# A change to a kernel

A Trainium2 kernel in raw Bass. Each change is traced through the code before it is run; then its result is given, and at the end why.

## The inputs

From the reference program:

~~~python
D_MODEL = 1024
BATCH = 1
SEQ = 256
DEPTH = 1
A_HEADS = 8
A_HEAD_DIM = 128
IDX_HEADS = 8
IDX_DIM = 64
TOPK_MAX = 256
Q_BLOCK = 128
REL_BUCKETS = 32
REL_MAX_DIST = 128
B_HEADS = 8
B_HEAD_DIM = D_MODEL // B_HEADS
B_CHUNK = 64
C_HEADS = 4
C_QK_DIM = 256
C_V_DIM = 512
C_CHUNK = 128
N_GROUPS = 4
EXPERTS_PER_GROUP = 8
N_EXPERTS = N_GROUPS * EXPERTS_PER_GROUP
EXPERT_TOPK = 2
D_EXPERT = 512
EPS = 1e-6
A_WIDTH = A_HEADS * A_HEAD_DIM
B_WIDTH = B_HEADS * B_HEAD_DIM
C_QK_WIDTH = C_HEADS * C_QK_DIM
C_V_WIDTH = C_HEADS * C_V_DIM
IN_SPLITS = (A_WIDTH, A_WIDTH, A_WIDTH, IDX_HEADS * IDX_DIM, IDX_DIM, IDX_HEADS,
             B_WIDTH, B_WIDTH, B_WIDTH, B_WIDTH,
             C_QK_WIDTH, C_QK_WIDTH, C_V_WIDTH, C_V_WIDTH,
             D_MODEL, D_MODEL, D_MODEL)
N_IN = sum(IN_SPLITS)
DEPTH_2 = 2
N_A = DEPTH_2 // 2
N_B = DEPTH_2 - N_A
D_FF = ((8 * D_MODEL // 3 + 127) // 128) * 128
FFN_RES_SCALE = 0.5
D_A = 2 * D_MODEL
CHUNK = 128
SGU_GROUPS = 8
def setup_inputs(seed=0):
    out = dict(first_inputs(seed))
    for name, value in second_inputs(seed + 1).items():
        if name != "x":
            out[name + "_2"] = value
    return out
def setup_inputs(seed=0):
    import zlib
    import numpy as np
    out = dict(_drawn_inputs(seed))
    spreads = {}
    factors = {'norm2_g': 2.765,
     'hgrn_norm_g': 4.145,
     'router_group_b': 64.0,
     'router_expert_b': 8.0,
     'ffn_norm_2': 3.866,
     'mix_norm_2': 3.916,
     'a_ln_g_2': 33.074,
     'a_ln_b_2': 32.238,
     'a_b_s_2': 4.81,
     'kv_norm_2': 20.349,
     'final_norm_2': 8.328}
    for name, (base, spread) in spreads.items():
        noise = np.random.default_rng([zlib.crc32(name.encode()), seed]).standard_normal(out[name].shape)
        drawn = base * np.exp(spread * noise) if base else spread * noise
        out[name] = jnp.asarray(drawn.astype(out[name].dtype))
    for name, factor in factors.items():
        out[name] = (out[name] * factor).astype(out[name].dtype)
    return out
~~~

## The kernel

This version passes the check below. Parts that the changes do not touch are left out, as marked.

~~~python
from contextlib import ExitStack
import numpy as np
import concourse.bass as bass
from concourse import mybir
F32 = mybir.dt.float32
F32R = mybir.dt.float32r
U32 = mybir.dt.uint32
I32 = mybir.dt.int32
ALU = mybir.AluOpType
ACT = mybir.ActivationFunctionType
AX = mybir.AxisListType.X
NR = 5
NH = 4
# ... lines 14 to 38 left out
class Waits:
    def __init__(self, e, at, dry):
        self.e, self.at, self.dry, self.past = e, at, dry, {}
    def wait_ge(self, *key):
        if key not in self.at:
            assert self.dry, key
            return
        s, v = self.at[key]
        if self.past.get(id(s), 0) < v:
            self.past[id(s)] = v
            self.e.wait_ge(s.sem, v)
# ... lines 50 to 64 left out
class Load:
    def __init__(self, n, slot, prev, dst, src, release=None):
        self.n, self.slot, self.prev, self.dst, self.src, self.release = n, slot, prev, dst, src, release
        self.succ, self.final, self.raw, self.after = None, None, None, None
        if prev:
            prev.succ = self
class Piece:
    def __init__(self, seq, load, view, n, ada=None, **info):
# ... lines 73 to 75 left out
        self.end, self.name, self.kind = info.get("end", False), info.get("name"), info.get("kind")
        self.width = info.get("width", 512)
        self.after = None
# ... lines 79 to 83 left out
    if len(shape) == 3:
        return z.rearrange("p (a b) -> p a b", a=shape[1])
    return z.rearrange("p (a b c) -> p a b c", a=shape[1], b=shape[2])
def rv(ap):
    return ap.bitcast(F32R)
def v256(ap):
    return ap.rearrange("p (c n) -> p c n", n=256)
def build(nc, a, out, scr):
    with ExitStack() as ctx:
        base = (nc.sbuf_base + 31) // 32 * 32
        placed = [0]
        def mem(off, n):
            placed[0] += 1
            return nc.alloc_sbuf_tensor_at(f"m{placed[0]}", [128, n], F32, offset=base + 4 * off)[:, :]
        def hl(offh, offl, n):
            return rv(v256(mem(offh, n))), rv(v256(mem(offl, n)))
        bank = [ctx.enter_context(nc.psum_tensor(f"bank{i}", [128, 512], F32)) for i in range(8)]
        signals, at, prefix = {}, {}, [""]
        def then_inc(ins, name, *keys, by=1):
            name = prefix[0] + name
            if name not in signals:
                signals[name] = Signal(ctx.enter_context(nc.semaphore(name)))
            s = signals[name]
            s.n += by
            for k in keys:
# ... lines 109 to 116 stand in the diff
        x = mem(22304, 2048).rearrange("p (t n) -> p t n", t=2)
        small = mem(24352, 512)
        KX = mem(53120, 36)
        for i, o in enumerate((31264, 24864, 45600, 48688)):
            slots["ex", i] = mem(o, 2048)
        for i in range(2):
            slots["ex", 9 + i] = mem(53184 + 2048 * i, 2048)
        for i in range(2):
            slots["over", i] = mem((26912, 35360)[i], 2048)
        slots["ex", 4] = mem(18432 + C_LV, 2048)
        for i in range(4):
            slots["ex", 5 + i] = mem(10240 + 2048 * i, 2048)
        for i, o in enumerate((37408, 39456, 41504, 43552, 28960)):
            slots["pre", i] = mem(o, 2048)
        for i in range(8):
            slots["ada", i] = mem(35360 + 2048 * i, 2048)
# ... lines 133 to 139 stand in the diff
        def tiny(n):
            o = top[0]
            top[0] += n
            assert top[0] <= 512
            return small[:, o:o + n]
        plan, G = [], {}
        tails, counts = {}, {}
        loads, XL, OL = [], {}, {}
        def load(dst, src, slot=None, release=None):
            if slot is None:
                kind, n = "raw", NR
                c = counts.get(kind, 0)
                counts[kind] = c + 1
                slot = (kind, c % n)
            ld = Load(len(loads), slot, tails.get(slot), dst, src, release)
            ld.raw = slots[slot]
            tails[slot] = ld
            loads.append(ld)
            return ld
        def plan_gemm1(name, W, kc, col0, ncols, width=512):
            G[name] = []
            per = 2048 // width
            for g in range(ncols // width):
                c = col0 + g * width
                for k0 in range(0, kc, per):
                    n = min(per, kc - k0)
                    ld = load(lambda r, n=n: r[:, 0:n * width].rearrange("p (k n) -> p k n", n=width),
                              W[k0 * 128:(k0 + n) * 128, c:c + width].rearrange("(k p) n -> p k n", p=128))
                    hn = per // 2
                    for q in range(0, n, hn):
                        m = min(hn, n - q)
                        G[name].append(Piece(plan, ld, ld.raw[:, q * width:(q + m) * width], m * width, name=name, g=g,
                                             k=k0 + q, m=m, width=width, end=k0 + q + m == kc))
        def plan_gemm2(name, W, kc, cols, evenodd=False):
            G[name] = []
            for g, c in enumerate(cols):
                for k0 in range(0, kc, 8):
                    ld = load(lambda r: r[:, 0:2048].rearrange("p (k n) -> p k n", n=256),
                              W[k0 * 128:(k0 + 8) * 128, c:c + 256].rearrange("(k p) n -> p k n", p=128))
                    for b in range(2):
                        v = ld.raw.rearrange("p (k n) -> p k n", n=256)
                        v = v[:, :, b:256:2] if evenodd else v[:, :, 128 * b:128 * b + 128]
                        G[name].append(Piece(plan, ld, v, 1024, name=name, g=g, b=b, k=k0,
                                             end=k0 + 8 == kc and (kc > 8 or b == 1)))
        def plan_ada(g, q, slot=None):
            ld = load(lambda r: r.rearrange("p (k n) -> p k n", n=512),
                      a["ada_w"][0][q * 512:(q + 1) * 512, g * 512:(g + 1) * 512].rearrange("(k p) n -> p k n", p=128), slot)
            G["ada", g, q] = [Piece(plan, ld, ld.raw.rearrange("p (k n) -> p k n", n=512), 2048, ada=(g, q))]
        def plan_branch(name, gcol, W, kc, adas):
            for i in range(4):
                plan_gemm2(f"{name}g{i}", win, 8, [gcol + 256 * i])
                plan_gemm2(f"{name}w{i}", W, kc, [256 * i])
                plan_ada(*adas[i])
        def expert_src(e, s):
# ... lines 194 to 200 stand in the diff
                    XL["set", q, s] = [load(lambda r: r, expert_src(4 * q + j, s), order.pop(0), ("exu", q, s))
                                       for j in range(4)]
            assert not order
        def plan_overflow():
            for e in range(32):
                for s in range(6):
                    OL[e, s] = load(lambda r: r, expert_src(e, s), ("over", s % 2), ("ovu", e, s))
        def plan_ffn(n):
            i, j = n // 2, n % 2
            w1, w2 = a["ffn_w_in_2"][i, j], a["ffn_w_out_2"][i, j]
            for p in range(12):
                if p < 11:
                    plan_gemm2(f"f{n}g{p}", w1, 8, [256 * p])
                    plan_gemm2(f"f{n}u{p}", w1, 8, [2816 + 256 * p])
                if p:
                    G[f"f{n}o{p - 1}"] = []
                    ld = load(lambda r: r.rearrange("p (k n) -> p k n", n=1024),
                              w2[256 * (p - 1):256 * p, :].rearrange("(k p) n -> p k n", p=128))
                    for q in range(2):
                        G[f"f{n}o{p - 1}"].append(Piece(plan, ld, ld.raw[:, 1024 * q:1024 * q + 1024], 1024, k=q))
        win = a["w_in"][0]
        def plan_first():
            G["first"] = []
            def quarter(name, col, c4, g):
                i = counts.get("half", 0)
                c = col + 256 * g
                ld = load(lambda r: r.rearrange("p (k n) -> p k n", k=2),
                          win[256 * c4:256 * c4 + 256, c:c + 512].rearrange("(k p) n -> p k n", p=128), ("half", i % 10))
                counts["half"], counts["raw"] = i + 1, 1
                tails["raw", i % 10 // 2] = ld
                G["first"].append(Piece(plan, ld, ld.raw.rearrange("p (k n) -> p k n", k=2), 1024, name=name, g=g, k=2 * c4,
                                        m=2, end=c4 == 3))
            def rows(name, col, half, g):
# ... lines 234 to 236 left out
                v = ld.raw.rearrange("p (k n) -> p k n", k=4)
                for i in range(2):
                    G["first"].append(Piece(plan, ld, v[:, :, 256 * i:256 * i + 256], 1024, name=name, g=g + i, k=4 * half,
                                            m=4, end=half == 1))
            for c4 in range(4):
                for s in range(2):
# ... lines 243 to 245 left out
                    G["shift", s, c4] = [Piece(plan, ld, ld.raw.rearrange("p (k n) -> p k n", n=256), 2048, ada=("shift", s))]
# ... lines 247 to 257 left out
        w3 = ld.raw[:, 0:576].rearrange("p (k n) -> p k n", n=72)
# ... lines 259 to 272 left out
        plan_branch("C", GC, a["w_branch_c"][0], 16, later[12:16])
        plan_gemm1("wo", a["w_out"][0], 8, 0, 1024)
        plan_experts()
        plan_overflow()
        counts["raw"] = 0
# ... lines 278 to 290 left out
        for half in range(2):
# ... lines 292 to 294 left out
            for q in range(2):
                for g in range(2):
                    G["bo"].append(Piece(plan, two[g], two[g].raw[:, 1024 * q:1024 * q + 1024], 1024, name="bo", g=g,
                                         k=4 * half + 2 * q, m=2, end=half == 1 and q == 1))
        plan_ffn(3)
        s, had = 0, [None] * NH
        for p in plan:
            p.before = None
            if p.ada is None:
                p.slot = s % NH
                p.H, p.L = hs[p.slot][:, 0:p.n], ls[p.slot][:, 0:p.n]
                p.before, had[p.slot] = had[p.slot], p
                s += 1
        last_wo, first_ffn = G["wo"][-1].j, G["f0g0"][0].j
        for p in plan[first_ffn:first_ffn + NH]:
            p.after = ("exu", 7, 2)
        def skey(p, what):
            return (what, p.j)
# ... lines 313 to 323 left out
               (36640, 36640, 35360, 35360, 43552, 43552, 44064, 44064))}
        shR, part32, csW = mem(51744, 512), tiny(4), mem(52256, 256).rearrange("p (k n) -> p k n", n=32)
        where = {3: 16, 4: 24}
        gt1, gt2 = mem(47664, 1024), mem(52096, 1024)
        n1j, n1D, n1F, n1G = mem(25248, 1024), mem(32288, 256), v256(mem(33312, 2048)), mem(32544, 512)
        hT = hl(27168, 29216, 2048)
        bf, bk, bq, bi = mem(24864, 2048), mem(31264, 2048), mem(33312, 2048), mem(35360, 2048)
        iq, ik, iw = mem(37408, 1024), mem(26912, 256), mem(38432, 16)
        ob = mem(38448, 2048)
        hg = [mem(40496 + 1024 * i, 1024) for i in range(4)]
        hgA = mem(44592, 1536).rearrange("p (g n) -> p g n", g=4)
        aq, ak, av = mem(46128, 2048), mem(48176, 2048), mem(50224, 2048)
        cq, ck, cv = mem(24864, 2048), mem(31264, 2048), mem(40496, 4096)
        aM, aU, aO, aB = mem(33312, 2048), mem(52272, 384), mem(52656, 384), tiny(8)
        iwT = mem(52656, 256)[64:72]
        aW, aR = mem(35360, 384), mem(35744, 1024)
        aWk = [aW[:, 0:128], aW[:, 128:384]]
        rot = mem(36768, 512)
        obj, oa = mem(40496, 2048), mem(35744, 2048)
        aE, aP = [mem(o, 384) for o in (37792, 44592, 44976)], [mem(o, 384) for o in (45360, 45744, 52272)]
        bgs = mem(33312, 512)
        mg = mem(33312, 2048)
        oaT = hl(44592, 46640, 2048)
        oc = mem(48688, 4096)
        cA, cJ = mem(35360, 768), mem(36128, 512)
        gs = {"A": mem(37152, 512), "B": mem(44064, 512), "C": mem(43552, 512)}
# ... lines 350 to 361 stand in the diff
        GW = mem(51760, 128).rearrange("p (t n) -> p t n", t=2)
        rk = mem(51888, 64)
        Sx = mem(33312, 2048).rearrange("p (t n) -> p t n", t=2)
        def ST(q):
            return rv(Sx[:, :, 128 * q:128 * q + 128])
        XG = mem(35360, 8192).rearrange("p (q k n) -> p q k n", q=NQ, k=8)
        parts_of = [(0, 1), (1, 4), (4, 8)]
        part_with = [0, 1, 1, 1, 2, 2, 2, 2]
        sg, hgx = mem(21504, 512), mem(44064, 512)
        eT = [mem(44576, 512), mem(45088, 512)]
        y = [mem(47664, 1024), mem(50736, 1024)]
        fin = [rv(mem(28960 + 512 * i, 512)) for i in range(4)]
        oX = v256(mem(37408, 2048))
        osg, ohg, oT = [[mem(39456 + 1024 * i + 512 * t, 512) for t in range(2)] for i in range(3)]
        oD, oG, of = mem(21504, 256), mem(21760, 64), osg[0]
        fg = [mem(42528, 1024), mem(43552, 1024)]
        nD, fj = mem(19456, 256), mem(19712, 1024)
        fgain = tiny(8)
        class Norm:
            def __init__(self, name, gain, src, ready, oT=35360, row=None):
                self.name, self.gain, self.src, self.ready = name, gain, src, ready
                self.sq, self.ss, self.half = tiny(4), tiny(2), tiny(2)
                both = mem(oT, 4096)
                self.T = rv(v256(both[:, 0:2048])), rv(v256(both[:, 2048:4096]))
                self.both = rv(both.rearrange("p (h c n) -> p c h n", h=2, c=8))
                self.row = row is not None and mem(row, 256)
# ... lines 388 to 399 left out
        kvT = hl(39456, 41504, 2048)
        fbuf = []
        for n in range(4):
            o = 24864 if n else 39456
            fbuf.append([rv(v256(mem(o + 512 * i, 512))) for i in range(4)] + [mem(o + 2048, 512), mem(o + 2560, 512), mem(o + 3072, 512)])
# ... lines 405 to 407 left out
        sT = hl(39456, 43552, 4096)
# ... lines 409 to 411 left out
        osT = hl(39456, 41504, 2048)
# ... lines 413 to 428 left out
        adas = {"A": later[0:4], "B": later[8:12], "C": later[12:16]}
        def reach(p):
            return min(last_wo + 1 if p.j <= last_wo else len(plan), p.j + NH)
# ... lines 432 to 455 left out
        def tensor(e, w):
# ... lines 457 to 471 left out
            def quads(o, s, m, first=True, last=True):
                for i in range(0, 128, 32):
                    ins = e.matmul(o[i:i + 32], s[:, i:i + 32], m, start=first, stop=last, skip_group_check=True)
                return ins
            def used(ins, p, *keys):
                then_inc(ins, "used", skey(p, "used"),
                         *[("full", k) for k in keys])
            def three(o, s, m, first, last, skip=False):
                e.matmul(o, s[0], m[0], start=first, stop=False, skip_group_check=skip)
# ... lines 481 to 488 left out
            def gemm1(name, X, ready, at=None):
                o = {}
                for p in walk(name):
# ... lines 492 to 494 left out
                    w.wait_ge(*skey(p, "L"))
# ... lines 496 to 504 left out
                    used(ins, p, *([(name, p.g, t) for t in range(2)] if p.end else []))
            def gemm2(name, X, ready, kc=8, at="m", mid=None):
                o = {}
                for p in walk(name):
                    w.wait_ge(*skey(p, "L"))
# ... lines 510 to 523 left out
                    used(ins, p, *([(name, p.g, p.b) if kc > 8 else (name, p.g)] if p.end else []))
            def gemm2_wide(name, N):
                for p in walk(name):
                    w.wait_ge(*skey(p, "L"))
# ... lines 528 to 534 left out
                    used(ins, p, (name, p.b))
# ... lines 536 to 589 left out
            def first():
                o = {}
                for n, p in enumerate(walk("first")):
                    keys = [(p.name, g) for g in groups(p)]
                    w.wait_ge(*skey(p, "L"))
                    if p.k == 0:
                        for j, key in enumerate(keys):
                            o[key] = take(4 + j if n == 2 else "m", *key)
                    step = 256 * len(keys)
                    for j, key in enumerate(keys):
                        if j and n in (1, 4, 7):
                            shift_rows(1, n // 3 + 1)
                        for b in range(2):
                            for i in range(p.m):
                                k = p.k + i
                                w.wait_ge(*h_ready(k))
                                ins = three(o[key][:, 256 * b:256 * b + 256], parts(p, step * i + 256 * j + 128 * b, 128),
                                            (hT[0][:, k, :], hT[1][:, k, :]), k == 0 and b == 0, k == 7, True)
                    used(ins, p, *(keys if p.end else []))
                    if n in (0, 3, 6):
                        shift_rows(0, n // 3 + 1)
                    if n in (1, 4, 7):
                        shift_columns(n // 3 + 1)
# ... lines 613 to 752 left out
            def branch(name, XT, ready, kc):
                for i in range(4):
                    if name == "C" and i == 2:
# ... lines 756 to 765 left out
            def warm(n, b=None):
                for _ in range(n):
                    e.matmul(bank[where_is["wo", 0, 1] if b is None else b][:, 0:128], K(C_ID), K(C_ONE), start=True, stop=True)
# ... lines 769 to 799 left out
            def router(g, b, ts=(0, 1)):
                for t in ts:
                    w.wait_ge("taken", ("r", g, t))
                    w.wait_ge("rWg")
                    for c in range(4):
                        ins = quads(b[t][:, 0:36], rF[g][:, c, 128 * t:128 * t + 128], rWg[:, 4 * g + c, :],
# ... lines 806 to 808 left out
            def w_out():
                o, lg = {}, {}
                def step(p, t):
                    for i in range(p.m):
                        k = p.k + i
                        w.wait_ge("mgL", k // 2)
                        if k == 0:
                            o[t] = take("m", "wo", p.g, t)
                        rows = slice(128 * t, 128 * t + 128)
                        ins = three(o[t][:, :], (mgT[0][:, k, rows], mgT[1][:, k, rows]), parts(p, 512 * i, 512),
# ... lines 819 to 821 left out
                for p in walk("wo"):
                    w.wait_ge(*skey(p, "L"))
                    if p.k < 4:
                        for t in range(2):
                            ins = step(p, t)
                        used(ins, p)
# ... lines 828 to 834 left out
                    for t in range(2):
                        for h in held:
                            ins = step(h, t)
                            if t:
                                used(ins, h, *([("wo", p.g, 1)] if h is p else []))
                        if t == 0:
                            full(ins, "wo", p.g, 0)
# ... lines 842 to 851 left out
            def route():
# ... lines 853 to 856 left out
                full(quads(b[:, 32:64], K(C_ONE), GW[:, 0, 0:32], first=False), "rank")
                b = take(2, "sum")
                quads(b[:, 0:32], K(C_ONE), GW[:, 0, 0:32], last=False)
                full(quads(b[:, 0:32], K(C_ONE), GW[:, 1, 0:32], first=False), "sum")
# ... lines 861 to 876 left out
            def up(q, s, b):
                for i in range(4):
                    k = 4 * (s % 2) + i
                    w.wait_ge("XG", part_with[q], k)
                    for j, ld in enumerate(XL["set", q, s]):
                        w.wait_ge("ld", ld.n)
                        ins = e.matmul(b[32 * j:32 * j + 32, :], XG[:, q, k, 32 * j:32 * j + 32], ld.raw[:, 512 * i:512 * i + 512],
                                       start=k == 0, stop=k == 7, skip_group_check=True)
                then_inc(ins, "ex_used", ("exu", q, s), ("full", ("eu", q, s // 2)))
            def down(q, s, b):
                for i in range(2):
                    c = 2 * (s - 4) + i
                    w.wait_ge("taken", ("et", q))
                    for n in range(2):
                        for j, ld in enumerate(XL["set", q, s]):
                            w.wait_ge(*(("ld", ld.n, i) if (q, s) == (NQ - 1, 5) else ("ld", ld.n)))
                            ins = e.matmul(b[n][32 * j:32 * j + 32, :], eT[q % 2][:, 128 * c + 32 * j:128 * c + 32 * j + 32],
                                           ld.raw[:, 1024 * i + 512 * n:1024 * i + 512 * n + 512], start=c == 0, stop=c == 3,
# ... lines 895 to 958 left out
            def overflow():
# ... lines 960 to 967 left out
                for ex in range(32):
                    for kind in range(2):
                        b = [take(2 * kind + t, "og", ex, kind, t) for t in range(2)]
                        for h in range(2):
                            ld = OL[ex, 2 * kind + h]
                            w.wait_ge("ld", ld.n)
                            for i in range(4):
                                k = 4 * h + i
                                w.wait_ge("taken", ("oX", k))
                                for t in range(2):
                                    ins = e.matmul(b[t][:, :], oX[:, k, 128 * t:128 * t + 128],
                                                   ld.raw[:, 512 * i:512 * i + 512], start=k == 0, stop=k == 7)
                            then_inc(ins, "used", ("ovu", ex, 2 * kind + h), *[("full", ("og", ex, kind, t)) for t in range(2)])
                    for t in range(2):
                        w.wait_ge("taken", ("og", ex, 1, t))
                        b = take(t, "ot", ex, t)
                        for c in range(4):
                            ins = e.transpose(b[:, 128 * c:128 * c + 128], ohg[t][:, c:512:4], K(C_ID))
                        full(ins, "ot", ex, t)
                    for h in range(2):
                        ld = OL[ex, 4 + h]
                        w.wait_ge("ld", ld.n)
                        for i in range(2):
                            c = 2 * h + i
                            for t in range(2):
                                w.wait_ge("taken", ("ot", ex, t))
                                for n in range(2):
                                    ins = e.matmul(acc_[2 * t + n][:, :], oT[t][:, 128 * c:128 * c + 128],
                                                   ld.raw[:, 1024 * i + 512 * n:1024 * i + 512 * n + 512],
                                                   start=ex == 0 and c == 0, stop=ex == 31 and c == 3, skip_group_check=True)
                        then_inc(ins, "used", ("ovu", ex, 4 + h), *([("full", ("oy", i)) for i in range(4)] if ex == 31 else []))
# ... lines 999 to 1014 left out
            def ffn(n, then=None):
                N, fb = nf[n], fbuf[n]
                def outs(c):
                    for p in walk(f"f{n}o{c}"):
                        w.wait_ge(*skey(p, "L"))
# ... lines 1020 to 1026 left out
                        used(ins, p, *([("fo", n, c)] if p.k == 1 else []))
# ... lines 1028 to 1032 left out
                def last_outs():
                    held = list(walk(f"f{n}o10"))
                    for q in range(2):
                        for t in range(2):
                            for p in held:
                                w.wait_ge(*skey(p, "L"))
                                w.wait_ge("fL", n, 10)
                                ins = out(10, p, t, q)
                                if q and t:
                                    used(ins, p, *([("fa", n, 3)] if p.k else []))
# ... lines 1043 to 1046 left out
                def first():
                    held = {z: list(walk(f"f{n}{z}0")) for z in "gu"}
                    o = {}
                    for part in range(2):
                        for z in "gu":
                            for p in held[z]:
                                w.wait_ge(*skey(p, "L"))
                                if part == 0 and p.b == 0:
                                    o[z] = take((4 if z == "g" else 6) if n else "m", p.name, 0)
                                for k in range(4 * part, 4 * part + 4):
                                    w.wait_ge(N.name, k // 2)
                                    ins = three(o[z][:, 256 * p.b:256 * p.b + 256], parts(p, 128 * k, 128),
                                                (N.T[0][:, k, :], N.T[1][:, k, :]), k == 0 and p.b == 0, k == 7, True)
                                if part:
                                    used(ins, p, *([(p.name, 0)] if p.b else []))
                            if part == 0 and z == "g" and n:
                                enter(N, 1)
                            if part == 0 and z == "u" and n == 0:
                                scatter(NQ - 1)
                    if n:
                        row(N, 5)
                for c in range(12):
                    if c == 0:
                        first()
# ... lines 1071 to 1120 left out
            def stick():
                def sums(j, first):
                    b = [take(first + i, "sc", j, i) for i in range(3)]
# ... lines 1124 to 1154 left out
            def values_in():
                b = take(7, "vv", 0)
                for p in walk("vv"):
                    w.wait_ge(*skey(p, "L"))
# ... lines 1159 to 1167 left out
                    used(ins, p, *([("vv", 0)] if p.end else []))
            def attention_out():
                o = {}
                for p in walk("bo"):
                    w.wait_ge(*skey(p, "L"))
# ... lines 1173 to 1186 left out
                    used(ins, p, *([("bo", p.g, t) for t in range(2)] if p.end else []))
# ... lines 1188 to 1210 left out
            first()
# ... lines 1212 to 1219 left out
            for p in walk("ik"):
                w.wait_ge(*skey(p, "L"))
# ... lines 1222 to 1224 left out
                used(ins, p, ("ik",))
# ... lines 1226 to 1246 left out
            branch("C", ocT, lambda k: ("ocT", k // 2), 16)
# ... lines 1248 to 1269 left out
            for p in walk("kk"):
                w.wait_ge(*skey(p, "L"))
# ... lines 1272 to 1279 left out
                used(ins, p, *([("kk2",)] if p.end else []))
# ... lines 1281 to 1289 left out
        def scalar(e, w):
# ... lines 1291 to 1299 left out
            def ahead(p):
                ahead_to(reach(p))
            def ahead_to(n):
                while split[0] < n:
                    q = plan[split[0]]
                    split[0] += 1
                    if q.ada is None:
                        w.wait_ge("ld", q.load.n)
                        if q.before:
                            w.wait_ge(*skey(q.before, "used"))
                        if q.after:
                            w.wait_ge(*q.after)
                        inc(e.activation(rv(fit(q.H, q.view.shape)), q.view, ACT.Copy), "h", skey(q, "H"))
            def walk(name):
                for p in G[name]:
                    ahead(p)
                    yield p
                    ticks.tick()
            def run(name, ev=None):
                for p in walk(name):
                    if p.end and ev:
                        ev(p)
# ... lines 1322 to 1486 left out
            def branch(name):
                for i in range(4):
                    def ev_gate(p):
# ... lines 1490 to 1494 left out
                        elif name == "C":
# ... lines 1496 to 1498 left out
                    if name == "C" and i == 3:
# ... lines 1500 to 1504 left out
            def mg_high(j):
                w.wait_ge(*skey(G["Cg3"][-1], "used"))
                w.wait_ge("mg", "C", j, 1)
                o = slice(512 * j, 512 * j + 512)
                inc(e.activation(mgT[0].rearrange("p c n -> p (c n)")[:, o], mg[:, o], ACT.Copy), "split", ("mgH", j))
            def x_scaled():
                w.wait_ge(*skey(G["wo"][-1], "used"))
# ... lines 1512 to 1556 left out
            def overflow():
# ... lines 1558 to 1561 left out
                for ex in range(32):
                    for t in range(2):
                        b = got("og", ex, 0, t)
                        if ex:
                            w.wait_ge("taken", ("og", ex - 1, 1, t))
                        taken(e.activation(osg[t], b[:, :], ACT.Silu), "og", ex, 0, t)
                    for t in range(2):
                        b = got("ot", ex, t)
                        if ex:
                            w.wait_ge("ovu", ex - 1, 5)
                        taken(e.activation(oT[t], b[:, :], ACT.Copy), "ot", ex, t)
# ... lines 1573 to 1599 left out
            def ffn(n, then=None, keep=False, enters=None):
                N, fb = nf[n], fbuf[n]
                ahead(G[f"f{n}g0"][0])
# ... lines 1603 to 1625 left out
                for c in range(12):
# ... lines 1627 to 1639 left out
                    if c == 11:
                        ahead(G[f"f{n}o10"][0])
# ... lines 1642 to 1755 left out
            first = [p.j for p in G["first"]]
# ... lines 1757 to 1764 left out
            ahead_to(first[0] + 1)
# ... lines 1766 to 1768 left out
            for c4 in range(1, 4):
                ahead_to(first[3 * c4 - 1] + 1)
                shift_copy(c4)
                ahead_to(first[3 * c4] + 1)
# ... lines 1773 to 1775 left out
            run("first", lambda p: (ev_bf if p.name == "bf" else ev_bq)(p))
# ... lines 1777 to 1826 left out
            branch("C")
            mg_high(3)
            def x_copy(g, t):
                b = got("r", g, t)
                taken(e.activation(rF[g][:, :, 128 * t:128 * t + 128], b[:, :].rearrange("p (c n) -> p c n", n=128), ACT.Copy),
                      "r", g, t)
            def x_square(g, t):
# ... lines 1834 to 1837 left out
                inc(e.activation(rj, x[:, t, 512 * g:512 * g + 512], ACT.Square, accum_out=ssq[:, c:c + 1]), "sq",
                    ("rsq", 2 * g + t))
            for p in walk("wo"):
# ... lines 1841 to 1912 left out
        def vector(e, w):
# ... lines 1914 to 1927 left out
            def ahead(p):
                ahead_to(reach(p))
            def ahead_to(n):
                while split[0] < n:
# ... lines 1932 to 1937 left out
                    w.wait_ge(*skey(q, "H"))
                    if q.before:
                        w.wait_ge(*skey(q.before, "used"))
                    inc(e.tensor_tensor(rv(fit(q.L, q.view.shape)), q.view, fit(q.H, q.view.shape), ALU.subtract), "l",
                        skey(q, "L"))
            def modulation(p):
# ... lines 1944 to 1946 left out
                for k in range(4):
# ... lines 1948 to 1955 left out
                    inc(ins, "ada", ("adak", g, q, k), *([("ada", g, q), skey(p, "L")] if k == 3 else []))
            def walk(name):
                for p in G[name]:
                    ahead(p)
                    yield p
                    ticks.tick()
            def run(name, ev=None):
                for p in walk(name):
                    if p.end and ev:
                        ev(p)
            def run_ada(g, q):
                for p in walk(("ada", g, q)):
# ... lines 1968 to 1970 left out
                    kind, half = g // 2, g % 2
                    if kind in where:
                        w.wait_ge("vt")
                        o = where[kind] + 4 * half
                        v = kind * 8 + 4 * half
                        taken(e.tensor_tensor(cols[:, o:o + 4], b[:, 0:512:128], VT[:, v:v + 4], ALU.add), "ada", g,
                              also=[("cols", g)])
                        if g in (6, 7, 8, 9):
                            b = got("adap", g)
                            w.wait_ge("vp")
                            c, r = 8 * (kind - 3), slice(64 * half, 64 * half + 64)
                            taken(e.tensor_tensor(colp[r, c:c + 8], b[r, 0:512:64], vp[r, c:c + 8], ALU.add), "adap", g,
                                  also=[("colp", g)])
                    else:
                        o = (gt1 if kind == 2 else gt2)[:, 512 * half:512 * half + 512]
                        w.wait_ge("gt_b", kind)
# ... lines 1987 to 2163 left out
            def branch(name):
                for i in range(4):
                    def ev_out(p):
                        n = 256 if name == "C" else 512
                        b = got(p.name, 0, p.b) if name == "C" else got(p.name, 0)
                        key = (p.name, 0, p.b) if name == "C" else (p.name, 0)
                        o = 256 * p.b if name == "C" else 0
# ... lines 2171 to 2176 left out
                        else:
                            c = o if name == "C" else 0
                            taken(e.tensor_tensor(s, s, b[:, 0:n], ALU.mult), *key, also=[("bsv", name, i, int(c > 0))])
                    if name == "C" and i == 1:
                        router_weights()
                    run(f"{name}g{i}")
                    if name == "C" and i == 3:
# ... lines 2184 to 2187 left out
                    if name == "C" and i == 2:
                        b = got("rbias")
                        taken(e.tensor_tensor(rt["bias"], b[:, 0:36], rB, ALU.add), "rbias")
            def mg_low(j):
                w.wait_ge("mgH", j)
                o = slice(512 * j, 512 * j + 512)
                H, L = [z.rearrange("p c n -> p (c n)")[:, o] for z in mgT]
# ... lines 2195 to 2354 left out
            def overflow():
# ... lines 2356 to 2365 left out
                for ex in range(32):
                    for t in range(2):
                        b = got("og", ex, 1, t)
                        w.wait_ge("taken", ("og", ex, 0, t))
                        if ex:
                            w.wait_ge("full", ("ot", ex - 1, t))
                        taken(e.scalar_tensor_tensor(out=ohg[t], in0=b[:, :], scalar=oG[:, 32 * t + ex:32 * t + ex + 1],
                                                     in1=osg[t], op0=ALU.mult, op1=ALU.mult), "og", ex, 1, t)
# ... lines 2374 to 2429 left out
            def ffn(n, then_=None, keep=False, enters=None):
                N, fb = nf[n], fbuf[n]
                ahead(G[f"f{n}g0"][0])
# ... lines 2433 to 2445 left out
                def ev_gate(c):
# ... lines 2447 to 2449 left out
                    if wide(c):
                        halves_added("g", c, 1)
                        w.wait_ge("fga", n, c, 1)
                        inc(e.tensor_tensor(v256(fb[4]), v256(fb[4]), factors, ALU.mult), "ffn", ("fg_", n, c))
# ... lines 2454 to 2457 left out
                    taken(e.tensor_tensor(v256(fb[4]), v256(b[:, :]), factors, ALU.mult), f"f{n}g{c}", 0, also=[("fg_", n, c)])
# ... lines 2459 to 2480 left out
                for c in range(12):
# ... lines 2482 to 2498 left out
                    if c == 11:
                        ahead(G[f"f{n}o10"][0])
# ... lines 2501 to 2611 left out
            first = [p.j for p in G["first"]]
# ... lines 2613 to 2646 left out
            ahead_to(first[0] + 1)
            h_low(0)
            ahead_to(first[2] + 1)
# ... lines 2650 to 2654 left out
            raw = VT[:, 120:128]
            inc(e.tensor_tensor(lbz, raw, raw, ALU.subtract), "lb", ("lb0",))
            for c4 in range(1, 4):
                ahead_to(first[3 * c4 - 1] + 1)
                gains(c4)
                h_whole(c4)
                ahead_to(first[3 * c4] + 1)
# ... lines 2662 to 2667 left out
            run("first", lambda p: ev_bf(p) if p.name == "bf" else None)
# ... lines 2669 to 2711 left out
            branch("C")
            mg_low(3)
            def ev_wo(p):
                for t in range(2):
                    b = got("wo", p.g, t)
                    w.wait_ge("gt", 5)
                    w.wait_ge(*(("x1", 1 - t, p.g - (t == 0)) if p.g or t else ("mgL", 3)))
                    taken(e.tensor_tensor(wos, b[:, :], gt1[:, 512 * p.g:512 * p.g + 512], ALU.mult), "wo", p.g, t)
                    w.wait_ge("taken", ("wo", p.g, t))
                    o = x[:, t, 512 * p.g:512 * p.g + 512]
                    inc(e.tensor_tensor(o, o, wos, ALU.add), "x", ("x1", t, p.g))
            run("wo", ev_wo)
# ... lines 2724 to 2780 left out
            for i in range(2):
                r = slice(64 * i, 64 * i + 64)
                ins = e.tensor_tensor(kk_of[i][i], v256(b[r, :]), nf[2].row[r].unsqueeze(1).to_broadcast([64, 2, 256]), ALU.mult)
            taken(ins, "kk2", also=[("kk2",)])
            def ev_q(i):
                def ev(p):
                    b = got(p.name, 0)
                    taken(e.scalar_tensor_tensor(out=v256(qq[:, 512 * i:512 * i + 512]), in0=v256(b[:, :]), scalar=0.125,
# ... lines 2789 to 2804 left out
        def gpsimd(e, w):
# ... lines 2806 to 2808 left out
            def run(name, ev=None):
                for p in G[name]:
                    if p.end and ev:
                        ev(p)
                    ticks.tick()
# ... lines 2814 to 2880 left out
            def branch(name):
                for i in range(4):
                    def ev_out(p):
                        o, n, b = (256 * p.b, 256, p.b) if name == "C" else (0, 512, 0)
# ... lines 2885 to 2910 left out
            branch("B")
            branch("C")
            when(e, w, lambda: w.wait_ge("ov_y"))
        def sync(e, w):
            split = [0]
            fetched = set()
            def fetch(ld):
                if ld.prev:
                    w.wait_ge(*(ld.prev.release or skey(ld.prev.final, "L")))
                kind, i = ld.slot
                if kind == "half" and i % 2 == 0:
                    kind, i = "raw", i // 2
                then_inc(e.dma_start(ld.dst(ld.raw), ld.src), f"ld_{kind}{i}", ("ld", ld.n), by=16)
                fetched.add(ld.n)
            def ahead(p):
                while split[0] < reach(p):
                    q = plan[split[0]]
                    split[0] += 1
                    if q.load.final is q and q.load.succ and q.load.succ.n not in fetched:
                        fetch(q.load.succ)
            def run(*names):
                for name in names:
                    for p in G[name]:
                        ahead(p)
            def first(kind, n):
# ... lines 2936 to 2942 stand in the diff
                        kind = g // 2
                        if kind == 2:
                            w.wait_ge(*skey(G["Aw3"][-1], "used"))
                        else:
                            w.wait_ge("full", ("ocT", 7))
                        then_inc(e.dma_start(gt1 if kind == 2 else gt2, a["ada_b"][0][kind * 1024:(kind + 1) * 1024]
                                             .partition_broadcast(128)), f"gt_in{kind}", ("gt_b", kind), by=16)
                    if name == "B" and i < 2:
                        fetch(first("ex", 9 + i))
                    if name == "C":
                        w.wait_ge("full", ("ocT", 7))
                        if i == 0:
                            router_in()
                        w.wait_ge(*skey(G["Bw3"][-1], "used"))
                        fetch(first("ex", i))
                        if i == 0:
                            w.wait_ge("taken", ("cd", 3))
                            fetch(first("ex", 4))
            def router_in():
                for dst, src in ((rW[:, :, 0:4], a["router_group_w"][0].rearrange("(k p) n -> p k n", p=128)),
                                 (rW[:, :, 4:36], a["router_expert_w"][0].rearrange("(k p) n -> p k n", p=128)),
                                 (rB[:, 0:4], a["router_group_b"][0].partition_broadcast(128)),
                                 (rB[:, 4:36], a["router_expert_b"][0].partition_broadcast(128))):
                    then_inc(e.dma_start(dst, src), "router_in", ("router",), by=16)
            def overflow():
                w.wait_ge("exu", NQ - 2, 3)
                for ex in range(32):
                    for s in range(6):
                        fetch(OL[ex, s])
                w.wait_ge("ov_y")
            then_inc(e.dma_start(vv2[0:8, :], a["c"][0].rearrange("(r n) -> r n", n=128)), "c_in", ("c",), by=16)
            then_inc(e.dma_start(x, a["x"][0].rearrange("(t p) n -> p t n", p=128)), "x_in", ("x",), by=16)
            for ld in first_loads:
                fetch(ld)
            then_inc(e.dma_start(KC[:, 256:], a["consts"][:, 256:C_N]), "consts_in", by=16)
            then_inc(e.dma_start(KX, a["consts"][:, C_N:]), "consts_in", ("consts",), by=16)
            for i, src in enumerate((a["ada_b"][0][3072:4096], a["ada_b"][0][4096:5120], a["norm2_g"][0])):
                then_inc(e.dma_start(vp[:, 8 * i:8 * i + 8], src.rearrange("(p k) -> p k", k=8)), "vp_in", ("vp",), by=16)
            run("first")
            w.wait_ge("full", ("shc", 3))
            then_inc(e.dma_start(aB[0:32, :], a["rel_bias"]), "rel_in", by=16)
            then_inc(e.dma_start(aO[0:32, :], a["buckets"]), "rel_in", ("rel_bias",), by=16)
            run("bi", "iq", "ik", "aq")
            w.wait_ge("aU")
            then_inc(e.dma_start(scr.ap().rearrange("(h n) -> h n", h=8), aU[0:8, :]), "scr_out", ("scr",), by=16)
            run("ak", "av")
            p = G["cq"][0]
            ahead(p)
            w.wait_ge("scr")
            w.wait_ge("full", ("hgo", 1, 1))
            skew = bass.AP(tensor=scr, offset=0, ap=[[1, 128], [384, 8], [1, 256]])
            then_inc(e.dma_start(aM.rearrange("p (h n) -> p h n", h=8), skew), "skew_in", ("aM",), by=16)
            run("cq", "ck", "cv", "bg")
            branch("A")
            for g in range(4):
                run(f"cg{g}", ("ada", *later[4 + g]))
            branch("B")
# ... lines 3000 to 3012 stand in the diff
                    if (q, s) == (NQ - 1, 3):
                        when(e, w, overflow)
                    if (q, s) == (NQ - 1, 5):
                        for ld in XL["set", q, s]:
                            w.wait_ge(*ld.prev.release)
                        for i in range(2):
                            for ld in XL["set", q, s]:
                                o = slice(1024 * i, 1024 * i + 1024)
                                then_inc(e.dma_start(ld.raw[:, o], ld.src[:, o]), f"ld_{'last' if i else ''}{ld.slot[0]}{ld.slot[1]}",
                                         ("ld", ld.n, i), by=16)
                        continue
                    for ld in XL["set", q, s]:
                        if ld.n not in fetched:
                            fetch(ld)
            for ld in loads:
                if ld.slot[0] == "raw" and ld.prev and ld.prev.release and not ld.release:
                    fetch(ld)
            w.wait_ge("exu", NQ - 1, 3)
            then_inc(e.dma_start(fg[0], a["final_norm_g"].partition_broadcast(128)), "fg_in0", ("fg", "xf"), by=16)
            for c in range(12):
                if c < 11:
                    run(f"f0g{c}", f"f0u{c}")
                if c:
                    run(f"f0o{c - 1}")
                if c == 4:
                    w.wait_ge("xf", 1)
# ... lines 3039 to 3072 left out
        assert all(at[k] == counted[k] for k in at)
# ... lines 3074 to 3102 left out
def kernel(**inputs):
# ... lines 3104 to 3110 left out
    for name, v in every.items():
        arrays[f"in_{name}"] = v
        a[name] = nc.dram_tensor(f"in_{name}", v.shape, mybir.dt.from_np(v.dtype), kind="ExternalInput").ap()
    out = nc.dram_tensor("out_0", (1, 256, 1024), F32, kind="ExternalOutput").ap()
    scr = nc.dram_tensor("scratch", (8 * 384,), F32, kind="Internal")
# ... lines 3116 to 3118 left out
~~~

## The check

Each version is built for the chip and then run in the instruction-level simulator with its race detector on. The run must end, and the outputs must be finite and agree with the reference within bounds. A version can fail by a data race, a semaphore race, a deadlock, NaN or inf, wrong values, a read of memory that it has not written, or a refusal by the build. The simulator fills memory that was never written with NaN and refuses most reads of bytes that still belong to an earlier tile.

## Change 1, to the kernel above

~~~diff
--- before.py
+++ after.py
@@ -109,8 +109,8 @@
                 at[k] = (s, s.n)
             ins.then_inc(s.sem, by)
         slots = {("raw", i): mem(2048 * i, 2048) for i in range(NR)}
-        hs = [mem(10240 + 1024 * i, 1024) for i in range(NH)]
-        ls = [mem(14336 + 1024 * i, 1024) for i in range(NH)]
+        hs = [mem(10240 + 1024 * ((i + 1) % NH), 1024) for i in range(NH)]
+        ls = [mem(14336 + 1024 * ((i + 1) % NH), 1024) for i in range(NH)]
         KC = mem(18432, C_N)
         VT = mem(22144, 128)
         V2 = mem(22272, 32)
@@ -133,7 +133,7 @@
         for i in range(10):
             slots["half", i] = mem(1024 * i, 1024)
         ex_first = [("ex", i) for i in (9, 10, 0, 1, 2, 3, 4)]
-        ex_raw, ex_split = [("raw", i) for i in range(5)], [("ex", i) for i in range(5, 9)]
+        ex_raw, ex_split = [("raw", i) for i in range(5)], [("ex", i) for i in (5, 7, 6, 8)]
         def K(c, n=128):
             return KC[:, c:c + n]
         top = [0]
@@ -194,7 +194,7 @@
             W = a[("expert_w_gate", "expert_w_up", "expert_w_down")[s // 2]][0, e]
             return W.rearrange("(p h k) n -> p h (k n)", p=128, h=2)[:, s % 2, :]
         def plan_experts():
-            order = ex_first + [("pre", i) for i in range(3)] + ex_raw + [("pre", 3)] + ex_split + [("pre", 4)]
+            order = ex_first + [("pre", i) for i in (4, 1, 0, 2)] + ex_raw + ex_split + [("pre", 3)]
             order += (ex_first + ex_raw + ex_split) * 9 + ex_first + ex_raw + ex_split[:3] + ex_raw + ex_first
             for q in range(NQ):
                 for s in range(6):
@@ -350,12 +350,12 @@
         obT = hl(24864, 31264, 2048)
         cgs = mem(35872, 512)
         ocT = hl(35360, 39456, 4096)
-        mgT = hl(26912, 28960, 2048)
+        mgT = hl(26912, 33312, 2048)
         rW, rWg, rWs = [mem(o, 288).rearrange("p (k n) -> p k n", n=36) for o in (50736, 21504, 21792)]
         rB = mem(51024, 36)
-        wos = mem(34336, 512)
-        rj = mem(34848, 512)
-        rF = [v256(mem(o, 1024)) for o in (33312, 44576)]
+        wos = mem(36384, 512)
+        rj = mem(36896, 512)
+        rF = [v256(mem(o, 1024)) for o in (35360, 44576)]
         rC = mem(51424, 128)
         xs = mem(26912, 2048).rearrange("p (t n) -> p t n", t=2)
         Z = mem(51064, 360)
@@ -2936,7 +2936,15 @@
                 return next(ld for ld in loads if ld.slot == (kind, n))
             def branch(name):
                 for i in range(4):
-                    run(f"{name}g{i}", f"{name}w{i}")
+                    run(f"{name}g{i}")
+                    if name == "C" and i == 3:
+                        w.wait_ge(*skey(G["Cg3"][-1], "used"))
+                        fetch(first("pre", 4))
+                        for p in G["Cw3"][:3]:
+                            ahead(p)
+                        w.wait_ge(*skey(G["Cw3"][1], "used"))
+                        fetch(first("pre", 1))
+                    run(f"{name}w{i}")
                     g, q = adas[name][i]
                     run(("ada", g, q))
                     if g in (4, 10) and q:
@@ -3000,13 +3008,15 @@
             branch("C")
             ahead(G["wo"][0])
             w.wait_ge(*skey(G["Cw3"][-1], "used"))
-            for i in range(3):
+            for i in (0, 2):
                 fetch(first("pre", i))
             run("wo")
-            w.wait_ge(*skey(G["wo"][-1], "used"))
-            for i in range(4):
-                fetch(first("ex", 5 + i))
-            fetch(first("pre", 4))
+            for pair in (G["wo"][-4:-2], G["wo"][-2:]):
+                i = (pair[0].slot + 1) % NH // 2
+                assert [(p.slot + 1) % NH for p in pair] == [2 * i, 2 * i + 1]
+                w.wait_ge(*skey(pair[1], "used"))
+                for kind in (5 + i, 7 + i):
+                    fetch(first("ex", kind))
             w.wait_ge("full", ("lg", 1))
             for q in range(NQ):
                 for s in range(6):
~~~

### Trace

**Step 1. Hunks in order.**
- h1: physical places of `hs` and `ls` rotate by one: slot i sits at 10240 / 14336 + 1024·((i+1)%4).
- h2: `ex_split` becomes ex 5, 7, 6, 8.
- h3: head of `order`: pre 4, 1, 0, 2, then raw, split, then pre 3. Before: pre 0, 1, 2, raw, pre 3, split, pre 4.
- h4: `mgT` low moves 28960 → 33312; `wos` → 36384, `rj` → 36896, `rF[0]` → 35360.
- h5: sync's `branch` splits g/w runs; in C, i == 3, it fetches pre 4 after `Cg3` and pre 1 after `Cw3[1]`.
- h6: after `Cw3[-1]` it fetches pre 0, 2; ex 5 to 8 are fetched in pairs as the last four `wo` pieces finish; the pre 4 fetch leaves this place.

**Step 2. Rotation and the ex pairs (h1, h2, h6).** `slots["ex", 5 + i] = mem(10240 + 2048 * i, 2048)`: ex 5 = 10240–12288 (physical H places 0, 1), ex 6 = H places 2, 3, ex 7 = L places 0, 1, ex 8 = L places 2, 3. For pair index i, the fetches of `5 + i` and `7 + i` cover exactly the H and L of places 2i, 2i+1. The wait is on `pair[1]` "used", from the later of two matmul groups on PE. The Trainium skill (TensorE) states that MATMULs complete in program order, so the first of the pair is done too. The builder's `assert` needs an odd slot for `wo[-4]`; the number of earlier non-ada pieces depends on omitted lines, so that assert is not decided here.

The order's tail: 21 + 9·16 = 165 loads, then ex_first 165–171, raw 172–176, split[:3] 177–179. Set (7,2) is 176–179, so ex 5, 7, 6 end there. ex 8 last appears at 164, in set (6,5). `p.after = ("exu", 7, 2)` still covers the first FFN pieces.

**Step 3. mgT low over mg (h4).** `mg = mem(33312, 2048)` is the same range as the new low half. Is `mg` destroyed while needed? `mg_high(j)` copies `mg[:, o]` to `mgT[0]` and signals `mgH`; `mg_low(j)` begins `w.wait_ge("mgH", j)` and works on the same 512-wide slice. The subtract's own line is omitted, but if it reads `mg` the output is the input elementwise, at equal addresses, with two inputs, so no 2-port mode splits it. No printed later line reads that slice of `mg`. Sx also covers 33312–35360, but it belongs to expert routing, after w_out's PE reads; the writer's wait is among the omitted lines.

**Step 4. rF[0], wos, rj at 35360–37408 (h4).** `ocT` high occupied 35360–39456 and is read by the C branch's matmuls. `wos` is written after `got("wo", ...)`, whose matmuls follow `Cw3` on PE. `rF[0]` is written after `got("r", g, t)`, which follows `x1`. Both come after `ocT`. `XG` q = 0, 1 covers 35360–37408 too; its writer comes after routing, and its waits are left out.

**Step 5. Early fetches (h5).** pre 4 is 28960–31008, which `mgT` low no longer uses. pre 1 is 39456–41504: `ocT` low starts at 39456 with 256 words per k, so k 0–7 end at 41504. `plan_gemm2` with kc = 16 gives Cw3 pieces (k0=0,b0), (0,b1), (8,b0), (8,b1). `Cw3[1]` used means that k 0–7 have been read for both b. `ahead` on `Cw3[:3]` precedes the wait, so the loads that PE needs are already issued. pre 0 and 2 wait for `Cw3[-1]`, when `ocT` is dead. These close.

**Step 6. Which set each pre slot serves now (h3).** `XL["set", q, s]` pops four slots per set.
- Before: ex_first 0–6, pre 0 at 7, pre 1, 2 at 8, 9, raw 10–14, pre 3 at 15, split 16–19, pre 4 at 20.
- After: ex_first 0–6, pre 4 at 7, pre 1, 0, 2 at 8–10, raw 11–15, split 16–19, pre 3 at 20.

Sets for q = 0: s1 = 4–7, s2 = 8–11, s3 = 12–15, s4 = 16–19, s5 = 20–23. pre 0 moves from s1 to s2; whether `XG` q 1–3 (36384–39456, pre 0's bytes) waits long enough is left out. pre 3 moves from (0,3), an up-projection set, to (0,5), a down-projection set with j = 0.

**Step 7. What else lives in pre 3?** pre 3 is 43552–45600. `hgx = mem(44064, 512)`, `eT = [mem(44576, 512), mem(45088, 512)]`: all three lie inside it. In the old plan pre 3 held up weights, and `up(0, 3)` finished reading them before hgx and eT of q = 0 were formed. Now it holds weights that `down(0, 5)` reads.

In `down`, PE waits `("taken", ("et", q))` and uses `eT[q % 2][:, 128 * c + 32 * j:...]` as stationary, with `ld.raw[:, 1024 * i + 512 * n:...+512]` moving. For q = 0, s = 5, j = 0, i = 1, n = 0 the moving operand is 43552 + 1024 = 44576 to 45088. That is `eT[0]` itself. One range cannot hold both expert activations and weights.

**Step 8. Is the DMA ordered with the eT write?** pre 3 has its first load here, so `ld.prev` is None and `fetch` waits on nothing. Sync reaches it in the loop after `("full", ("lg", 1))` and the fetches of (0,0)–(0,4). PE waits for ld 20 only in `down(0, 5)`, after `taken ("et", 0)`. Forming eT needs the up results, whose weights are loads 0–15; none of those semaphores proves load 20 done or not started. The Trainium skill's DMA page says nothing orders DMAs across engines except completion semaphores. No printed line orders the writes of 44064–45088 against this DMA. If some omitted wait did order them, either the weights or eT would still be overwritten.

**Step 9. Weighing.** Most moves close. The assert and the XG waits rest on omitted lines. The pre 3 reassignment is a conflict on every schedule: DMA writes 43552–45600 while hgx and eT[0] are written and read in the same bytes, unordered. The forecast is a data race, with wrong values behind it.

Verdict before the run: it fails with a data race (chance of passing: 4 in 100).

### Result

The version failed with a data race.

~~~text
RaceCondition: Single-core race (core 0)
WRITE(m144_192) without proper synchronization with prior op WRITE(m36_84) that updates ld_pre3 to 16, but this WRITE only waited on ld_pre3 >= 0. The prior op is SDMA packets on HWDGE queue of SP (qSPDynamicHW) engines 0,1,2,3,4,5,6,7,8,9,10,11,12,13,14,15 (#154 on engine 0).
Prior Instruction I-557 :  SP DMACopy wait:S[full7]>=36 out=[dt.float32@m36_84_set:[[2048, 128], [1, 2048]]] in=[dt.float32@in_expert_w_down_set+2048:[[4096, 128], [1, 2048]]] queue=qSPDynamicHW mode=Copy oob_is_err=True cce_op=AluOpType.bypass single_packet=False ant_dge_precooked=True  update:S[ld_pre3]+=16
Current Instruction I-20342 : DVE TensorScalarPtr wait:S[dve_route]>=18 out=[dt.float32@m144_192_set:[[512, 128], [1, 512]]] in=[dt.float32@bank2_set:[[512, 128], [1, 512]], dt.float32@m18_66_set+157:[[512, 128], [1, 1]], dt.float32@m143_191_set:[[512, 128], [1, 512]]] op0=AluOpType.mult reverse0=False op1=AluOpType.mult reverse1=False apply_transpose=False is_tensor_scalar_addr=False is_scalar_tensor_tensor=True is_tensor_tensor_scan=False negate_second_output=False  update:S[bank2_dve]++1
~~~

## Trying a fix

Steps 7 and 8 found this. The message's `m144_192` is `hgx` at 44064–44576, written by DVE I-20342; `ld_pre3` belongs to SP's DMA I-557 of `expert_w_down` into 43552–45600, load 20. One repair is to have pre 3 read out before `hgx` is formed: an up-projection place, at most 15.

~~~diff
--- before.py
+++ after.py
@@ -195,5 +195,5 @@
             return W.rearrange("(p h k) n -> p h (k n)", p=128, h=2)[:, s % 2, :]
         def plan_experts():
-            order = ex_first + [("pre", i) for i in (4, 1, 0, 2)] + ex_raw + ex_split + [("pre", 3)]
+            order = ex_first + [("pre", i) for i in (4, 1, 0, 2, 3)] + ex_raw + ex_split
             order += (ex_first + ex_raw + ex_split) * 9 + ex_first + ex_raw + ex_split[:3] + ex_raw + ex_first
             for q in range(NQ):
~~~

Pre 3 becomes load 11, in set (0,2), so `up(0, 2)` has waited for its DMA and read it before `up(0, 3)` can fill the bank behind `hgx`. The count stays 21; raw takes 12–16 and split 17–20, each exactly 16 loads before its next use, as in later rounds. The build passed the pair `assert`. The remaining risk is pre 0 in (0,2) against left-out `XG` waits, though no earlier race was reported there. Chance of passing: 83 in 100.

The patched version passed the check.

The passing run confirms that pre 3 as load 11, read in `up(0, 2)`, is compatible with `hgx` and `eT`; it was not run on a chip. This cures the fault and adds no wait. It gives up the change's last place for pre 3, and raw and split each move one index later. No hunk was tested alone. The forecast's risk about the `XG` waits rested on left-out lines.

## Why change 1 failed

The rule is the code's own: a preload slot that shares bytes with `hgx` and `eT` must be read out before they are written. Before the change, index 15 protected these bytes: it is the last load of (0, 3), and `up(0, 3)` waits for it and reads it before it raises `("full", ("eu", q, s // 2))`.

A chip would be harmed: `down(0, 5)` needs load 20's weights and `eT[0]` in the same bytes, whichever write lands last. Nor is the order fixed: the DMA page of the Trainium skill makes only the full semaphore count proof of landing, and the `hgx` write waits for no count of `ld_pre3`.

The trace in hindsight. Steps 7 and 8 decided it. The run reported the `hgx` write; the `eT[0]` overlap follows from the code.

Step 6 is false in "`XG` q 1–3 (36384–39456, pre 0's bytes)": pre 0 is 37408 to 39456, and with 1024 words per q from 35360 that is q 2 and 3 only.

Step 2 left the `assert` open; the program was built, so it holds. The `XG` waits of steps 4 and 6 and the `mg_low` subtract of step 3 rested on left-out lines; the patched version keeps those placements, so the simulator finds no fault there.

To carry over. When a change permutes which preload slot serves which load, list every other buffer inside each slot's bytes, and check for each that its use and the slot's do not overlap: either the slot's new reader finishes before the buffer is written, or the slot's load starts after the buffer's last use.
